# A change to a kernel

A Trainium2 kernel in raw Bass. Each change is traced through the code before it is run; then its result is given, and at the end why.

## The inputs

From the reference program:

~~~python
D_MODEL = 2048
BATCH = 1
SEQ = 256
DEPTH = 1
DEC_BATCH = 8
DEC_SEQ = 4
PAST_LEN = 1024
PAGE_SIZE = 128
MIX_WIDTH = D_MODEL
A_WIDTH = MIX_WIDTH // 2
A_GROUPS = 8
A_CH = A_WIDTH // A_GROUPS
A_CHUNK = 128
B_WIDTH = MIX_WIDTH - A_WIDTH
B_HEADS = 8
B_HEAD_DIM = B_WIDTH // B_HEADS
B_KV_HEADS = 2
B_GQA = B_HEADS // B_KV_HEADS
IDX_HEADS = 16
IDX_DIM = 64
TOPK_MAX = 256
Q_BLOCK = 128
REL_BUCKETS = 32
REL_MAX_DIST = 128
MEM_LEN = 256
MEM_HEADS = 4
MEM_HEAD_DIM = 128
MEM_WIDTH = MEM_HEADS * MEM_HEAD_DIM
N_GROUPS = 4
EXPERTS_PER_GROUP = 4
N_EXPERTS = N_GROUPS * EXPERTS_PER_GROUP
TOP_K_IN_GROUP = 2
EXPERT_FF = 512
EPS = 1e-6
IN_SIZES = (A_WIDTH, A_WIDTH, B_HEADS * B_HEAD_DIM, B_KV_HEADS * B_HEAD_DIM, B_KV_HEADS * B_HEAD_DIM, IDX_HEADS * IDX_DIM, IDX_DIM, IDX_HEADS)
IN_COLS = 2 * A_WIDTH + B_HEADS * B_HEAD_DIM + 2 * B_KV_HEADS * B_HEAD_DIM + IDX_HEADS * IDX_DIM + IDX_DIM + IDX_HEADS
kernel_name = 'hymba_gmlp_dsa_hmoe_decode_step'
~~~

The reference program's inputs, by name, type and shape:

~~~text
x_prompt: float32 [1, 256, 2048]
x_sample: float32 [8, 4, 2048]
cache_k: float32 [1, 80, 128, 2, 128]
cache_v: float32 [1, 80, 128, 2, 128]
cache_idx_k: float32 [1, 80, 128, 64]
cache_mem_k: float32 [1, 8, 256, 4, 128]
cache_mem_v: float32 [1, 8, 256, 4, 128]
page_table: int32 [8, 8]
mem_prompt: float32 [1, 256, 2048]
norm_mix: float32 [1, 2048]
w_in: float32 [1, 2048, 4688]
a_vnorm: float32 [1, 8, 128]
a_ws: float32 [1, 8, 128, 128]
a_b: float32 [1, 8, 128]
b_qnorm: float32 [1, 128]
b_knorm: float32 [1, 128]
rel_bias: float32 [32, 8]
w_out: float32 [1, 2048, 2048]
norm_mem: float32 [1, 2048]
mem_wq: float32 [1, 2048, 512]
mem_wk: float32 [1, 2048, 512]
mem_wv: float32 [1, 2048, 512]
mem_qnorm: float32 [1, 128]
mem_knorm: float32 [1, 128]
mem_wo: float32 [1, 512, 2048]
norm_ffn: float32 [1, 2048]
w_group: float32 [1, 2048, 4]
b_group: float32 [1, 4]
w_router: float32 [1, 2048, 16]
b_router: float32 [1, 16]
w_gate: float32 [1, 16, 2048, 512]
w_up: float32 [1, 16, 2048, 512]
w_down: float32 [1, 16, 512, 2048]
~~~

## The kernel

This version passes the check below. Parts that the changes do not touch are left out, as marked.

~~~python
import numpy as np
import concourse.bass as bass
from concourse import mybir
from contextlib import ExitStack
F32 = mybir.dt.float32
I32 = mybir.dt.int32
U32 = mybir.dt.uint32
ALU = mybir.AluOpType
ACT = mybir.ActivationFunctionType
AX = mybir.AxisListType
D = 2048
T = 256
NB, NS = 8, 4
R = NB * NS
NT = T + R
# ... lines 16 to 22 left out
NEXP, FF = 16, 512
CAP = 64
NOVF = 8
STRIP = 32
NLIGHT = 5
NEARLY = 2
NFIXED = 2
NFULL = NEXP - NLIGHT
PSTAR = NFULL - 1 + NEARLY
NBK = NFULL + (NLIGHT + 1) // 2
BSTAR = PSTAR - NEARLY // 2
NBLK = NBK + NOVF
EMPTY = 512
BIG = 1.0e30
TAKEN = -3.0e38
SCALE = 128.0 ** -0.5
ROWS = (128, 128, R)
CHUNKS = (9, 7, 8, 6, 4, 5, 2, 3, 0, 1)
TOPK_STEP = 9
# ... lines 42 to 48 stand in the diff
CONST_COLS["iota_t"] = (NCONST, NT)
BUCKET_COLS = NKEY + 384
def t5_bucket(dist):
    d = np.maximum(dist, 0)
    ratio = np.log(np.maximum(d, 1).astype(np.float32) / np.float32(16)) / np.float32(np.log(8.0))
    large = np.minimum(16 + (ratio * np.float32(16)).astype(np.int32), 31)
    return np.where(d < 16, d, large)
def shape_constants():
    c = np.zeros((128, NCONST + NT), np.float32)
    def put(name, a):
        at, w = CONST_COLS[name]
        c[:a.shape[0], at:at + w] = a
# ... lines 61 to 69 left out
    put("pick", np.concatenate([np.tile(np.eye(32, dtype=np.float32), (1, 8)), pick]))
# ... lines 71 to 74 left out
    r, s = np.ogrid[0:32, 0:4]
    put("newcausal", np.where(s <= r % 4, 0, -BIG).astype(np.float32))
    r, h, q = np.ogrid[0:128, 0:8, 0:4]
    put("relmask", ((r // 32 == q) & (h >= 0)).astype(np.float32).reshape(128, 32))
    put("tok", (p + 128 * np.arange(3)[None, :] - EMPTY).astype(np.float32))
    put("sub", (p % 16).astype(np.float32))
    put("page", (p // 16 == np.arange(8)[None, :]).astype(np.float32))
    put("iota_e", np.broadcast_to(np.arange(16), (128, 16)).astype(np.float32))
    put("iota_b", np.broadcast_to(np.arange(8), (128, 8)).astype(np.float32))
# ... lines 84 to 89 stand in the diff
        bu = t5_bucket(PAST + qq - np.arange(NKEY))
        bk[qq * 32 + bu, np.arange(NKEY)] = 1
    bu = t5_bucket(255 - np.arange(384))
    bk[bu, NKEY + np.arange(384)] = 1
    return c, bk
def decode_step(nc, consts, buckets, x_prompt, x_sample, cache_k, cache_v, cache_idx_k, cache_mem_k,
# ... lines 96 to 100 left out
    with ctx:
# ... lines 102 to 114 left out
        def early(w):
            at = cursor[0]
# ... lines 117 to 134 left out
        X = sb("X", 6144)
        hx = X[:, :].rearrange("p (t d) -> p t d", t=3)
# ... lines 137 to 145 left out
        C_ = NC[:, KT * NT:2 * KT * NT]
        mixT = C_[:, :].rearrange("p (k t) -> p k t", k=KT)
        memT = C_[:, 0:4096].rearrange("p (k t) -> p k t", k=KT)
        XNN = sb("XNN", 4400 + 2048)
        XN = XNN[:, 0:4400]
# ... lines 151 to 161 left out
        natS = sb("natS", 256)
        SQ = sb("SQ", 1024)
# ... lines 164 to 174 left out
        small = sb("small", 512)
        ids = sb("ids", 128, I32)
# ... lines 177 to 183 left out
        def cc(name, rows=128):
            at, w = CONST_COLS[name]
            return cst[0:rows, at:at + w]
        ident = cc("ident")
        PS = ctx.enter_context(nc.psum_tensor("PS", [128, 8, 512], F32))
# ... lines 189 to 192 left out
        def S(name):
            if name not in sems:
                sems[name] = ctx.enter_context(nc.semaphore(name))
            return sems[name]
# ... lines 197 to 199 left out
        ITEMS = [("in", c, win_v[:, :, c * 512:min(c * 512 + 512, w_in.shape[2])]) for c in CHUNKS[:6]]
# ... lines 201 to 205 left out
        NITEM = len(ITEMS)
# ... lines 207 to 234 left out
        RAW_ITEMS = (("in", 9), ("in", 7), ("in", 8))
# ... lines 236 to 324 left out
        gain_x = gcol[:, 48:64].rearrange("p (h i) -> p i h", h=2).unsqueeze(3).broadcast_to([128, 8, 2, CAP])
        sg, hid = C_[:, 2560:3072], C_[:, 3072:3584]
        hT = C_[:, 3584:3840].rearrange("p (f r) -> p f r", f=4)
        hTs = C_[:, 4416:4416 + 4 * STRIP].rearrange("p (f r) -> p f r", f=4)
        sg_star, hid_star = SQ[:, 0:256], SQ[:, 256:512]
        ysb = XN[:, 0:2048].rearrange("p (b x) -> p b x", b=2)
        tabS = sb("tabS", NBLK, U32)
        tabF = small[:, 256:256 + 3 * NBLK]
# ... lines 333 to 345 stand in the diff
            return p if p < NFULL - 1 else NFULL - 1 + (p - NFULL + 1) // 2 if p < PSTAR else BSTAR + (p - PSTAR) // 2 + (p > PSTAR)
        def hidden_of(p):
            return p + 1 + (p > PSTAR)
        def strips_before(p):
            return 2 * (p - NFULL + 1)
# ... lines 351 to 357 stand in the diff
        row_hot = SQ[:, 0:6 * CAP].rearrange("p (n r) -> p n r", n=6)
        hot0, rank0, passed0 = natS[:, 64:256].rearrange("p (t r) -> p t r", t=3), natS[:, 24:27], natS[:, 28:31]
        blk_tab = SQ[:, 6 * CAP:6 * (CAP + 3 * NBLK)].rearrange("p (n b) -> p n b", n=6)
        blk_tok, blk_wgt, blk_rs = (blk_tab[:, :, NBLK * i:NBLK * (i + 1)] for i in range(3))
        blk_hot = SQ[:, 6 * CAP + 18 * NBLK:6 * CAP + 24 * NBLK].rearrange("p (n b) -> p n b", n=6)
        MU = len(UNITS)
        UNITS_M = [(t, h, 256) for t in range(2) for h in range(4)]
        NLOT = NEXP * NL
# ... lines 366 to 372 stand in the diff
            v = route[:, r_at[0]:r_at[0] + w]
            r_at[0] += w
            return v if len(shape) == 1 else v.rearrange("p (t n) -> p t n", t=shape[0])
# ... lines 376 to 380 left out
        lower = SQ[:, 6 * CAP:6 * CAP + 256].rearrange("p (e f) -> p e f", e=16)
# ... lines 382 to 399 left out
        def item_normed(eng, n):
            done = [m for m in range(NITEM) if ITEMS[m][0] not in ("mv", "out", "mq") and ITEMS[m][:2] not in RAW_ITEMS]
            eng.wait_ge(S("normed"), done.index(n) + 1)
        def item_out(eng, n):
            if n in FOLDED:
                eng.wait_ge(S("misc_free"), groups_through(("fold", n)))
            else:
                eng.wait_ge(S("acc_out"), n + 1)
        def bc(ap, axis, shape):
            return ap.unsqueeze(axis).broadcast_to(shape)
        @block.sync
        def _(sp):
            for t in range(2):
                sp.dma_start(hx[:, t, :], x_prompt[0, t * 128:(t + 1) * 128, :]).then_inc(S(f"x_in{t}"), 16)
            sp.dma_start(hx[0:R, 2, :], x_sample.rearrange("b s d -> (b s) d")).then_inc(S("x_in2"), 16)
            n = 0
            for kind, c, wv in ITEMS + [("wo", c, wo_v[:, :, c * 512:(c + 1) * 512]) for c in range(4)]:
                if (kind, c) == ("out", 2):
                    rw = routeW.rearrange("p (k n) -> p k n", k=KT)
                    sp.wait_ge(S("routew_zero"), 1)
                    for cols, w in ((rw[:, :, 0:4], w_group), (rw[:, :, 4:20], w_router)):
                        sp.dma_start(cols, w[0].rearrange("(k p) n -> p k n", p=128)).then_inc(S("routew_in"), 16)
                    for cols, b in ((routeB[:, 0:4], b_group), (routeB[:, 4:20], b_router)):
                        sp.dma_start(cols, bass.AP(b.tensor, 0, [[0, 128], [1, b.shape[1]]])).then_inc(S("routew_in"), 16)
                if n == 0:
                    sp.dma_start(W80, wv).then_inc(S("w80_in"), 16)
                    n = 4
                    continue
                for q in range(4 if kind != "wo" else 1):
                    if n >= 2 * NSLOT:
                        sp.wait_ge(S("ring_free"), n - NSLOT + 1)
# ... lines 431 to 433 left out
                    if n == 9:
                        sp.wait_ge(S("x_laid_v"), 4)
                        sp.wait_ge(S("x_laid_a"), 8)
                        sp.dma_start(xts, C_).then_inc(S("xT_saved"), 16)
                        for t in range(2):
                            sp.dma_start(memX[:, t, :], mem_prompt[0, t * 128:(t + 1) * 128, :]).then_inc(S(f"mem_in{t}"), 16)
            sp.wait_ge(S("stored_in6"), 16 * 5)
            for e in range(NEXP):
                expert = e
                if e == NFIXED:
                    sp.wait_ge(S("hot_ready"), 3)
                if e >= NFIXED:
                    expert = sp.value_load(ids_order[:, e:e + 1], min_val=0, max_val=NEXP - 1)
                for i, (wv, part) in enumerate(LOTS):
                    lot = NL * e + i
                    sp.wait_ge(S("moe_free"), lot + 1)
                    if lot == 4:
                        sp.wait_ge(S("stored_mv0"), 16)
                    sp.dma_start(ring_at[lot % NRING], lot_of(wv, expert, part)).then_inc(S(f"moe_in{lot % NRING}"), 16)
            sp.wait_ge(S("route_ready"), 1)
            nov = sp.value_load(ids_nov, min_val=0, max_val=NOVF)
            sp.wait_ge(S("moe_free"), FREED)
            with sp.Fori(0, NOVF) as b:
                with sp.If(b < nov):
                    e = sp.value_load(ids[0:1, bass.ds(b + 91, 1)], min_val=0, max_val=NEXP - 1)
# ... lines 459 to 471 stand in the diff
            pool.wait_ge(S("misc_ready"), groups_through("memory_rows"))
            ik = cache_idx_k[0].rearrange("n (i r) d -> (n i) (r d)", r=8)
            ck = cache_k[0].rearrange("n (i r) c d -> (n i) (r c d)", r=8)
            cv = cache_v[0].rearrange("n (i r) c d -> (n i) (r c d)", r=8)
            def gather(out, table, b, done):
                nc.gpsimd.indirect_dma_start(out, None, table, bass.IndirectOffsetOnAxis(ap=gidx[:, b:b + 1], axis=0))\
                    .then_inc(S(done), 16)
# ... lines 479 to 512 left out
            for t in range(3):
                pool.wait_ge(S("row_out"), 4 * t + 4)
                pool.dma_start(nsc[t * 128:t * 128 + ROWS[t], :], hx[0:ROWS[t], t, :]).then_inc(S("n_out"), 16)
# ... lines 516 to 518 left out
            def block_rows(b, buf, done):
                nc.gpsimd.indirect_dma_start(xg[:, buf, :], None, nsc.rearrange("t (h d) -> (t h) d", h=2),
                                             bass.IndirectOffsetOnAxis(ap=tabS[:, b:b + 1], axis=0),
                                             bounds_check=2 * NT - 1, oob_is_err=False).then_inc(S(done), 16)
            for b in range(1, NBK):
                if b >= 2:
                    pool.wait_ge(S("xt_ready"), b - 1)
                block_rows(b, b % 2, f"xg_in{b % 2}")
            pool.wait_ge(S("route_ready"), 1)
            nov = pool.value_load(ids_nov, min_val=0, max_val=NOVF)
            for b in range(NOVF):
# ... lines 530 to 535 stand in the diff
            ring_n, misc = [0], [0]
            def acc(n, t):
                return PS[:, strip_bank(n) if t == 2 else 3 * (n % 2) + t, :]
            def first_rows():
# ... lines 540 to 563 left out
            def strips(lhs, q, n, ws, width, st, sp_):
# ... lines 565 to 606 left out
            def fold(n):
# ... lines 608 to 625 left out
            def done(last):
# ... lines 627 to 655 left out
            def index_pair(i):
# ... lines 657 to 660 left out
                banks = (group(), group())
# ... lines 662 to 681 left out
            def index_raw(j):
                pe.wait_ge(S("misc_free"), groups_through(("keys", 2 * j + 1)))
                banks = (group(), group())
# ... lines 685 to 915 left out
            for q in range(4):
                next_slot()
                pe.wait_ge(S("h_laid"), 4 * q + 4)
                for h in range(4):
# ... lines 920 to 927 left out
                    if (q, h) == (1, 2):
# ... lines 929 to 934 left out
                        mm(PS[:, 5, 2:2 + R], cc("ones"), sq_tmp[:, T:NT], start=False, stop=True).then_inc(S("h_sums"), 1)
# ... lines 936 to 1075 left out
            for x in range(2):
                for t in range(3):
                    for half in range(2):
                        at = half * 1024 + x * 512
                        last = mm(PS[64 * half:64 * half + 64, 2 + x, :], hot0[0:ROWS[t], t, :], hx[0:ROWS[t], t, at:at + 512],
                                  start=t == 0, stop=t == 2)
                last.then_inc(S("route_sum"), 1)
            keep_clock(1)
            def rows_t(k):
                for i in range(8):
# ... lines 1086 to 1094 stand in the diff
                                  ysb[rows, k, 512 * x:512 * x + 512], start=True, stop=True)
                    else:
                        for x in range(2):
                            last = mm(PS[32 * x:32 * x + 32, banks + half, :], slot_w[rows, k, T:NT],
                                      ysb[rows, k, 512 * x:512 * x + 512], start=True, stop=True)
                return last
            def combine_step(k, s):
                if s == 0:
                    if k < NFULL - 1:
# ... lines 1104 to 1114 stand in the diff
                pe.wait_ge(S("comb_free"), b * NCOMB_OV + (NCOMB_IN + s))
                for half in range(2):
                    rows = slice(64 * half, 64 * half + 64)
                    last = mm(PS[:, 6 + half, :], slot_w[rows, 0, TOKENS[s // 2]:TOKENS[s // 2] + 128],
                              ysb[rows, 0, 512 * (s % 2):512 * (s % 2) + 512], start=True, stop=True)
                last.then_inc(S("comb"), 1)
            def lots_of(landed, g):
                return [landed(2 * g + half).rearrange("p (k n) -> p k n", k=8) for half in range(2)]
# ... lines 1123 to 1153 left out
            def light_gate_up(x, sub, landed, between):
                for kt in range(KT):
                    if kt % 3 == 2:
                        between(kt // 3)
                    if kt % 8 == 0:
                        weights = lots_of(landed, kt // 8)
                    for c, last in enumerate(strip_products(x, sub, 2, weights, kt)):
                        if kt % 8 == 7 and c % 2:
                            last.then_inc(S("moe_free"), 1)
            def strip_hidden_t(src):
                for f in range(4):
                    for c in range(2):
                        rows = slice(64 + 32 * c, 96 + 32 * c)
# ... lines 1167 to 1183 stand in the diff
                    last = put(PS[:, bank, 64 * f:64 * f + 64], hid[64:128, f:FF:4], cst[64:128, 64:128])
                return last
            def down_products(bank, w, f):
                for x in range(2):
# ... lines 1188 to 1199 left out
            def star_down(landed):
                for q in range(2):
                    w = landed(4 + q).rearrange("p (f n) -> p f n", f=2)
                    for f in range(2 * q, 2 * q + 2):
                        down_products(4, w, f)
# ... lines 1205 to 1215 stand in the diff
                    lot = NL * p + i
                    pe.wait_ge(S(f"moe_in{lot % NRING}"), 16 * (lot // NRING + 1))
                    return ring_at[lot % NRING]
                return landed
# ... lines 1220 to 1226 left out
            block_rows_t(0)
            keep_clock(1)
            def tables(s):
# ... lines 1230 to 1238 stand in the diff
                if p == PSTAR:
                    pe.wait_ge(S("xt_laid"), BSTAR + 2)
                    star_gate_up(lots_at(p), gap(p))
                    pe.wait_ge(S("hidden"), PSTAR + 1)
                    hidden_t(2).then_inc(S("ht_ready"), 1)
                    combine_step(COMBINED_IN[p], 4)
                    pe.wait_ge(S("hidden"), PSTAR + 2)
                    strip_hidden_t(hid_star).then_inc(S("ht_ready"), 1)
                    pe.wait_ge(S("ht_laid"), PSTAR + 2)
# ... lines 1248 to 1250 left out
                if p < NFULL - 1:
# ... lines 1252 to 1254 left out
                    pe.wait_ge(S("hidden"), p + 1)
                    hidden_t().then_inc(S("ht_ready"), 1)
                    if p:
                        combine_step(p - 1, 4)
                    pe.wait_ge(S("ht_laid"), p + 1)
                    if p:
# ... lines 1261 to 1266 stand in the diff
                    block_rows_t(b + 1)
                pe.wait_ge(S("hidden"), hidden_of(p))
# ... lines 1269 to 1279 stand in the diff
                            with pe.If(o < nov):
                                def landed(i):
                                    lots = len(range(SPARE[i], NLOT, NRING))
# ... lines 1283 to 1286 left out
                                pe.wait_ge(S("xt_laid"), o + (NBK + 1))
                                gate_up(landed, lambda s: None)
                                pe.wait_ge(S("hidden"), o + (NEXP + 2))
                                hidden_t(2).then_inc(S("ht_ready"), 1)
                                pe.wait_ge(S("ht_laid"), o + (NEXP + 2))
                                down(landed, 0)
# ... lines 1293 to 1313 stand in the diff
            own = Chain(act, "act_step")
            misc = [0]
            act.dma_start(ident, consts[:, 0:128]).then_inc(S("ident_in"), 16)
            for i, g in enumerate((norm_mix, norm_mem, norm_ffn, norm_mix)):
# ... lines 1318 to 1320 left out
            def row_squares():
                for t in range(2):
# ... lines 1323 to 1325 left out
                    A(nT_[:, 0:D], hx[:, t, :], ACT.Square, accum_out=xss[:, t:t + 1]).then_inc(S("rowsq"), 1)
                for t in range(1, 3):
                    for q in range(4):
                        act.wait_ge(S("xr_ready"), 4 * t + q + 1)
                        rows = PS[:, (4 * t + q) % 8, :].rearrange("p (k t) -> p k t", k=4)[:, :, 0:ROWS[t]]
                        A(xT[:, 4 * q:4 * q + 4, t * 128:t * 128 + ROWS[t]], rows, ACT.Copy).then_inc(S("x_laid_a"), 1)
# ... lines 1332 to 1494 left out
            act.dma_start(relR, bass.AP(rel_bias.tensor, 0, [[0, 4], [8, 32], [1, 8]])).then_inc(S("rel_in"), 16)
            act.dma_start(ids[:, 16:80], bass.AP(page_table.tensor, 0, [[0, 128], [1, NB * NPAGE]])).then_inc(S("pt_in"), 16)
# ... lines 1497 to 1501 left out
            def bias_tables():
                bank = take()
                own(A(TOEP[0:8, :], bank[0:8, 0:384], ACT.Copy))
                A(biasSm[0:R, 1024:NKEY], bank[0:R, 384:388], ACT.Copy).then_inc(S("misc_free"), 1)
# ... lines 1506 to 1510 left out
            for i, g in ((0, b_qnorm), (1, b_knorm), (3, mem_knorm)):
                act.dma_start(gh[:, 128 * i:128 * i + 128], bass.AP(g.tensor, 0, [[0, 128], [1, 128]])).then_inc(S("gh_in"), 16)
            act.dma_start(gav[:, :], bass.AP(a_vnorm.tensor, 0, [[0, 128], [1, 1024]])).then_inc(S("gh_in"), 16)
            for j in range(4):
                act.dma_start(gavS[32 * j:32 * j + 32, :].rearrange("p (c d) -> p c d", c=2),
                              bass.AP(a_vnorm.tensor, 128 * j, [[0, 32], [512, 2], [1, 128]])).then_inc(S("gh_in"), 16)
            for c in range(2):
                for j in range(4):
                    act.dma_start(abS[32 * j:32 * j + 32, c:c + 1],
                                  bass.AP(a_b.tensor, 512 * c + 128 * j, [[0, 8], [1, 4], [1, 1]])).then_inc(S("ws_in"), 16)
                    act.dma_start(wsS[32 * j:32 * j + 32, 4 * c:4 * c + 4],
                                  bass.AP(a_ws.tensor, (4 * c + j) * 128 * 128, [[0, 8], [128, 4], [1, 4]])).then_inc(S("ws_in"), 16)
# ... lines 1523 to 1525 left out
            for n in range(N_OUT):
# ... lines 1527 to 1546 left out
                if n == 6:
                    act.wait_ge(S("toep_out"), 16)
                    act.dma_start(biasT, bass.AP(toep.tensor, 127, [[384, 128], [128 * 385, 8], [1, 256]])).then_inc(S("biasT_in"), 16)
# ... lines 1550 to 1566 left out
            for x in range(2):
# ... lines 1568 to 1571 left out
                for part in range(3):
# ... lines 1573 to 1575 left out
                    else:
                        A(PTs[0:R, x, 1024:1152], PS[0:R, 6 + g % 2, 0:128], ACT.Copy).then_inc(S("kt_free"), 1)
# ... lines 1578 to 1589 left out
            for k in range(KT):
                act.wait_ge(S("h_add"), k + 1)
                A(nT[:, k, :], hT1[:, k, :], ACT.Copy, scale=gcol[:, 16 + k:17 + k]).then_inc(S("h_laid"), 1)
# ... lines 1593 to 1609 left out
            for u in range(len(UNITS_M) + 4):
                if u < len(UNITS_M):
                    t, h, _ = UNITS_M[u]
                    act.wait_ge(S("unit_max"), MU + u + 1)
                    A(SQv[:, u % 4, :], PS[:, u % 2, 0:256], ACT.Exp, bias=st_neg[:, u % 4:u % 4 + 1],
                      scale=q_rs[:, 4 * t + h:4 * t + h + 1], accum_out=st_sum[:, u % 4:u % 4 + 1]).then_inc(S("unit_exp"), 1)
# ... lines 1616 to 1644 left out
            for k in range(KT):
                act.wait_ge(S("h_add"), KT + k + 1)
                A(nT2[:, k, :], hT2[:, k, :], ACT.Copy, scale=gcol[:, 32 + k:33 + k]).then_inc(S("h_laid"), 1)
# ... lines 1648 to 1650 left out
            def rows_out(g):
                t, q = g // 4, g % 4
                act.wait_ge(S("row_turned"), g + 1)
                A(hx[0:ROWS[t], t, 512 * q:512 * q + 512], PS[0:ROWS[t], q, :], ACT.Copy).then_inc(S("row_out"), 1)
# ... lines 1655 to 1662 left out
            def full_silu(p):
                at = 2 * NBLK + block_of(p)
                act.wait_ge(S("moe_free"), NL * p + NRING + 4)
                A(sg[64:128, :], PS[0:64, 2, :], ACT.Silu, scale=tabF[0:64, at:at + 1]).then_inc(S("silu"), 1)
# ... lines 1667 to 1669 left out
            def strip_hidden(n):
                act.wait_ge(S("ht_ready"), n)
                A(hTs, PS[:, 3, 0:4 * STRIP].rearrange("p (f r) -> p f r", f=4), ACT.Copy).then_inc(S("ht_laid"), 1)
            def strip_rows(b, sub, bank):
                act.wait_ge(S("comb"), NCOMB * (b - 1))
                for x in range(2):
                    last = A(ysb[64 + STRIP * sub:64 + STRIP * sub + STRIP, b % 2, 512 * x:512 * x + 512],
                             PS[64 + 32 * x:96 + 32 * x, bank, :], ACT.Copy)
                last.then_inc(S("y_strips"), 1)
            for p in range(NEXP):
                b, sub = block_of(p), sub_of(p)
# ... lines 1681 to 1683 left out
                elif p == PSTAR:
                    full_silu(p)
                    A(sg_star[64:128, :], PS[0:64, 3, 0:256], ACT.Silu,
                      scale=strips[0:64, 0, BSTAR + 2 - NFULL:BSTAR + 3 - NFULL]).then_inc(S("silu"), 1)
# ... lines 1688 to 1691 left out
                else:
                    act.wait_ge(S("moe_free"), NL * p + NRING + 4)
                    A(sg[64:128, 0:256], PS[0:64, 2, 0:256], ACT.Silu,
                      scale=strips[0:64, sub, b + 1 - NFULL:b + 2 - NFULL]).then_inc(S("silu"), 1)
                    strip_hidden(hidden_of(p))
                    if p < NEXP - 1:
                        act.wait_ge(S("moe_free"), NL * p + NRING + NL)
                        strip_rows(b, sub, 4 + sub)
            act.wait_ge(S("route_ready"), 1)
            nov = act.value_load(ids_nov, min_val=0, max_val=NOVF)
            with act.Fori(0, NOVF) as b:
                with act.If(b < nov):
                    act.wait_ge(S("moe_free"), b * NL + (FREED + 4))
                    act.wait_ge(S("ov_rs"), b + 1)
                    A(sg[64:128, :], PS[0:64, 2, :], ACT.Silu, scale=over_rs[0:64, :]).then_inc(S("silu"), 1)
# ... lines 1707 to 1713 stand in the diff
        def _(dve):
            V = nc.vector
            own = Chain(dve, "dve_step")
            V.memset(small[:, 160:166], 1.0).then_inc(S("x_cleared"), 1)
            own(V.memset(ones_row, 1.0))
            TT, TS, STT = V.tensor_tensor, V.tensor_scalar, V.scalar_tensor_tensor
            def rsqrt(y, x, total, scale, a):
                own(TS(x, total, scale, EPS, ALU.mult, ALU.add))
# ... lines 1722 to 1727 left out
            def first_rows():
# ... lines 1729 to 1749 left out
                for k in range(KT):
                    STT(nT[:, k, :], xT[:, k, :], gcol[:, k:k + 1], PS[:, 6, 0:NT], ALU.mult, ALU.mult).then_inc(S("n_laid"), 1)
# ... lines 1752 to 1764 left out
            def norm_item(n):
# ... lines 1766 to 1768 left out
                row = natS[:, b * 128:b * 128 + 128]
                if kind == "in" and c in (4, 5):
# ... lines 1771 to 1773 left out
                    group_norm(row.unsqueeze(1), 0, 1, gain.unsqueeze(1)).then_inc(S("normed"), 1)
# ... lines 1775 to 1777 left out
                elif c == 6:
# ... lines 1779 to 1782 left out
                    group_norm(row.unsqueeze(1), 0, 1, gain.unsqueeze(1)).then_inc(S("normed"), 1)
# ... lines 1784 to 1795 left out
                else:
                    dve.wait_ge(S("misc_free"), groups_through(("spatial", 0)))
                    own(TT(nat[:, b, :, :], nat[:, b, :, :], vn[:, :, c * 512:c * 512 + 512], ALU.mult))
                    TT(row, row, vnS[:, c, :], ALU.mult).then_inc(S("normed"), 1)
# ... lines 1800 to 1811 left out
            TS(gidx, gsum[:, 0:8], 16.0, cc("sub"), ALU.mult, ALU.add).then_inc(S("gidx_ready"), 1)
            dve.wait_ge(S("rel_in"), 16)
            TT(relX.rearrange("p (h q) -> p h q", h=8), bc(relR, 2, [128, 8, 4]),
               cc("relmask").rearrange("p (h q) -> p h q", h=8), ALU.mult).then_inc(S("rel_ready"), 1)
# ... lines 1816 to 1824 left out
            TT(Wz[:, 0:128].rearrange("p (j r) -> p j r", j=4), bc(wiM, 1, [128, 4, 32]),
               cc("wmask").rearrange("p (j r) -> p j r", j=4), ALU.mult).then_inc(S("wz_ready"), 1)
# ... lines 1827 to 1853 left out
            TT(workS[0:R, PAST:NKEY], PS[64:64 + R, 2, 0:NS], cc("newcausal", R), ALU.add).then_inc(S("scoreS"), 1)
# ... lines 1855 to 1865 left out
            TT(wsN, wsN, bc(cc("tril"), 1, [128, 8, 128]), ALU.mult).then_inc(S("ws_masked"), 1)
            dve.wait_ge(S("biasT_in"), 16)
            def own_unit(u):
# ... lines 1869 to 1879 left out
                TS(buf, buf, st_inv[:, u % 4:u % 4 + 1], None, ALU.mult).then_inc(S("unit_normed"), 1)
# ... lines 1881 to 1898 left out
            TT(maskS[:, PAST:NKEY], maskS[:, PAST:NKEY], cc("newcausal", R), ALU.add).then_inc(S("topkS"), 1)
# ... lines 1900 to 1911 left out
            def sample_probs(x):
# ... lines 1913 to 1915 left out
                TT(PN[:, x * 32:x * 32 + 32].rearrange("p (b s) -> p b s", b=8), bc(PB[:, x, PAST:NKEY], 1, [128, 8, 4]),
                   cc("newmask")[:, x * 32:x * 32 + 32].rearrange("p (b s) -> p b s", b=8), ALU.mult).then_inc(S("s_probs"), 1)
# ... lines 1918 to 1951 left out
            for h in range(4):
                dve.wait_ge(S("q_squared"), h + 1)
                TS(mqTv[:, h, :], PS[:, h, 0:NT], qcol, None, ALU.mult).then_inc(S("q_laid"), 1)
# ... lines 1955 to 1975 left out
            def mem_sample_norm():
                dve.wait_ge(S("m_exp"), 1)
                own(V.reciprocal(rx[:, 2:3], rx[:, 1:2]))
                TS(PBm, PBm, rx[:, 2:3], None, ALU.mult).then_inc(S("m_probs"), 1)
            for u in range(len(UNITS_M) + 1):
                if u < len(UNITS_M):
# ... lines 1982 to 1985 left out
                    at = slice(u % 4, u % 4 + 1)
# ... lines 1987 to 1992 left out
                if v >= 0:
                    at = slice(v % 4, v % 4 + 1)
                    dve.wait_ge(S("unit_exp"), MU + v + 1)
                    own(V.reciprocal(st_inv[:, at], st_sum[:, at]))
                    TS(SQv[:, v % 4, :], SQv[:, v % 4, :], st_inv[:, at], None, ALU.mult).then_inc(S("unit_normed"), 1)
# ... lines 1998 to 2034 left out
            chosen(AS[0:R, 2:3, :], slice(2, 3), R, 1.0, ALU.is_le).then_inc(S("picked"), 1)
# ... lines 2036 to 2052 left out
            TT(hot0, bc(cc("iota_r"), 1, [128, 3, CAP]), bc(rank0, 2, [128, 3, CAP]), ALU.is_equal).then_inc(S("hot_ready"), 1)
# ... lines 2054 to 2100 left out
            TT(blk_wgt, blk_hot, bc(w_tok, 2, [128, 6, NBLK]), ALU.mult).then_inc(S("hot_ready"), 1)
# ... lines 2102 to 2108 left out
            TS(tabS[:, :], PS[:, 7, 0:NBLK], 2.0, cc("half"), ALU.mult, ALU.add).then_inc(S("tab_ready"), 1)
            V.tensor_copy(tabF, PS[:, 7, 0:3 * NBLK]).then_inc(S("tab_ready"), 1)
# ... lines 2111 to 2114 left out
            def add_rows(s, banks=6):
                t, x = s // 2, s % 2
                if s < 4:
                    out = hx[:, t, :].rearrange("p (h x c) -> p h x c", h=2, x=2)[:, :, x, :]
                    return TT(out, out, PS[:, banks:banks + 2, :], ALU.add)
                for x in range(2):
                    out = hx[0:R, 2, :].rearrange("p (h x c) -> p h x c", h=2, x=2)[:, :, x, :]
                    last = TT(out, out, PS[32 * x:32 * x + 32, banks:banks + 2, :], ALU.add)
                return last
            def combined(k, steps):
# ... lines 2125 to 2130 stand in the diff
            own(TT(lo, bc(under[0:1, :], 1, [1, 8, 16]), bc(cc("iota_b", 1), 2, [1, 8, 16]), ALU.is_le))
            own(TT(hi, bc(upto[0:1, :], 1, [1, 8, 16]), bc(cc("iota_b", 1), 2, [1, 8, 16]), ALU.is_gt))
            own(TT(lo, lo, hi, ALU.mult))
            own(TT(lo, lo, bc(cc("iota_e", 1), 1, [1, 8, 16]), ALU.mult))
            own(V.tensor_reduce(r_own, lo, AXX, ALU.add))
            V.tensor_copy(ids_exp, r_own).then_inc(S("route_ready"), 1)
            for sub in range(2):
                for c in range(4):
# ... lines 2139 to 2144 stand in the diff
                dve.wait_ge(S("silu"), p + 1)
                at = 2 * NBLK + block_of(p)
                STT(hid[64:128, :], PS[64:128, 2, :], tabF[64:128, at:at + 1], sg[64:128, :],
                    ALU.mult, ALU.mult).then_inc(S("hidden"), 1)
            def full_rows(p):
                dve.wait_ge(S("moe_free"), NL * p + NRING + NL)
                V.tensor_copy(ysb[:, block_of(p) % 2, :], PSF[:, 2048:3072]).then_inc(S("y_out_psum"), 1)
            def strip_rows(b, sub, bank):
                for x in range(2):
                    last = V.tensor_copy(ysb[STRIP * sub:STRIP * sub + STRIP, b % 2, 512 * x:512 * x + 512],
                                         PS[32 * x:32 * x + 32, bank, :])
                last.then_inc(S("y_strips"), 1)
            def next_rows(b, x):
                dve.wait_ge(S("xt_ready"), b + 1)
                lay_rows(x).then_inc(S("xt_laid"), 1)
# ... lines 2160 to 2167 stand in the diff
                    if p:
                        combined(p - 1, (4,))
                    next_rows(p + 1, XT)
                    full_rows(p)
                elif p == PSTAR:
                    full_hidden(p)
                    dve.wait_ge(S("silu"), PSTAR + 2)
                    STT(hid_star[64:128, :], PS[64:128, 3, 0:256], strips[64:128, 0, BSTAR + 2 - NFULL:BSTAR + 3 - NFULL],
                        sg_star[64:128, :], ALU.mult, ALU.mult).then_inc(S("hidden"), 1)
                    combined(COMBINED_IN[p], (4,))
                    full_rows(p)
# ... lines 2179 to 2191 stand in the diff
                        strip_rows(b, sub, 4 + sub)
            nov = dve.value_load(ids_nov, min_val=0, max_val=NOVF)
            with dve.Fori(0, NOVF) as b:
                with dve.If(b < nov):
                    dve.wait_ge(S("xt_ready"), b + (NBK + 1))
                    lay_rows().then_inc(S("xt_laid"), 1)
                    slot_weights(0, tabF[:, bass.ds(b + NBK, 1)], tabF[:, bass.ds(b + (NBLK + NBK), 1)])
                    TS(over_rs, cc("ones")[:, 0:1], tabF[:, bass.ds(b + (2 * NBLK + NBK), 1)], None, ALU.mult).then_inc(S("ov_rs"), 1)
                    dve.wait_ge(S("silu"), b + (NEXP + 2))
                    STT(hid[64:128, :], PS[64:128, 2, :], over_rs[64:128, :], sg[64:128, :], ALU.mult, ALU.mult)\
                        .then_inc(S("hidden"), 1)
                    dve.wait_ge(S("moe_free"), b * NL + (FREED + NL))
                    V.tensor_copy(ysb[:, 0, :], PSF[:, 0:1024]).then_inc(S("y_out_psum"), 1)
                    for s in range(NCOMB_OV):
                        dve.wait_ge(S("comb"), b * NCOMB_OV + (NCOMB_IN + s + 1))
                        if s < 4:
                            last = add_rows(s)
                        else:
# ... lines 2210 to 2222 stand in the diff
        'b_group', 'w_router', 'b_router', 'w_gate', 'w_up', 'w_down']
_OUTS = [(1, T, D), (NB, NS, D), (1, 1, T, 2, 128), (1, 1, T, 2, 128), (1, 1, T, 64), (1, 1, 256, 4, 128),
         (1, 1, 256, 4, 128), (1, NB, NS, 2, 128), (1, NB, NS, 2, 128), (1, NB, NS, 64), (1, NB, NS, 8, 128)]
# ... lines 2226 to 2242 left out
~~~

## The check

Each version is built for the chip and then run in the instruction-level simulator with its race detector on. The run must end, and the outputs must be finite and agree with the reference within bounds. A version can fail by a data race, a semaphore race, a deadlock, NaN or inf, wrong values, a read of memory that it has not written, or a refusal by the build. The simulator fills memory that was never written with NaN and refuses most reads of bytes that still belong to an earlier tile. The race detector takes semaphore waits and drains, with what follows from them, as order. Queue order serves between TensorE's matmuls and transposes, except in the row-tile case below; on another engine it does not order a compute instruction's write after an earlier compute instruction's read, whatever the distance. It also counts as data races, when nothing orders them, two engines on one PSUM bank and 32-partition quadrant, reads included; two matmuls from different row tiles of one tiling mode into one bank and quadrant; and two Pool instructions in which different Q7 cores both read or both write the same 16 partitions, the cores being counted from each operand's start partition. A wait on an engine's compute instruction covers its earlier compute instructions. Most reads of SBUF or PSUM bytes last written under another tensor's name are refused, padding included.

## Change 1, to the kernel above

~~~diff
--- before.py
+++ after.py
@@ -42,7 +42,7 @@
 CONST_COLS, _at = {}, 0
 for _name, _w in (("ident", 128), ("tril", 128), ("rank", 128), ("ones", 128), ("causal", 128),
                   ("blk", 128), ("pick", 256), ("wmask", 128), ("newmask", 64), ("newcausal", 4),
-                  ("relmask", 32), ("tok", 3), ("sub", 1), ("page", 8), ("iota_e", 16), ("iota_b", 8), ("fold", 32), ("iota_r", 64), ("half", 1)):
+                  ("relmask", 32), ("tok", 3), ("sub", 1), ("page", 8), ("iota_e", 16), ("iota_b", 8), ("fold", 32), ("iota_r", 64), ("half", 1), ("quad", 1)):
     CONST_COLS[_name] = (_at, _w)
     _at += _w
 NCONST = _at
@@ -84,6 +84,7 @@
     put("iota_r", np.broadcast_to(np.arange(64), (128, 64)).astype(np.float32))
     put("iota_t", np.broadcast_to(np.arange(NT) - EMPTY, (128, NT)).astype(np.float32))
     put("half", ((p >= 64) + 2 * EMPTY).astype(np.float32))
+    put("quad", (p // 32 + 4 * EMPTY).astype(np.float32))
     put("fold", (p % 32 == np.arange(32)[None, :]).astype(np.float32))
     bk = np.zeros((128, BUCKET_COLS), np.float32)
     for qq in range(4):
@@ -333,13 +334,17 @@
         rnk, s32, l32, later = (small[:, 352 + 16 * i:368 + 16 * i] for i in range(4))
         strips = small[:, 416:424].rearrange("p (s b) -> p s b", s=2)
         over_rs = small[:, 490:491]
+        last_tab, last_at, last_out = small[:, 424:427], small[:, 428:429], small[:, 430:431]
+        last_hots = natS[:, 64:256].rearrange("p (i t r) -> p i t r", i=2, t=3)
+        last_hot = last_hots[:, 0, :, :]
+        last_rows = XN[:, 0:512]
+        ids_prompt, ids_sample = ids[:, 114:115], ids[:, 115:116]
         iota_t = gh[:, 0:NT]
         slot_w = C_[:, 3840:3840 + 2 * NT].rearrange("p (b t) -> p b t", b=2)
         NCOMB, NCOMB_OV = 5, 6
         KEYS_WITH_Q = 9
         TOKENS = (0, 128, NT - 128)
         ROW0 = NBK * CAP
-        LAST = [(t, x) for t in range(3) for x in range(2)]
         def sub_of(p):
             return p % 2
         def block_of(p):
@@ -351,7 +356,7 @@
         def rows_of(b):
             return XT2 if b == BSTAR + 1 else XT
         COMBINED_IN = {p: p - 1 for p in range(1, NFULL)}
-        COMBINED_IN.update({PSTAR: BSTAR - 1, PSTAR + 1: BSTAR, PSTAR + 2: BSTAR + 1})
+        COMBINED_IN.update({PSTAR: BSTAR - 1, PSTAR + 1: BSTAR, PSTAR + 2: BSTAR + 1, NEXP - 1: NBK - 1})
         ids_nov, ids_exp = ids[0:1, 90:91], ids[0:1, 91:91 + NOVF]
         ids_order = ids[0:1, 16:32]
         ids_slot, ids_blk = ids[:, 80:86], ids[:, 108:114]
@@ -366,7 +371,7 @@
         HELD = [(NLOT - 2 + i) % NRING for i in range(2)]
         SPARE = [i for i in range(NRING) if i not in HELD][:NL]
         FREED = NLOT + NRING - 2
-        NCOMB_IN = NCOMB * (NBK - 1)
+        NCOMB_IN = NCOMB * NBK
         r_at = [0]
         def r(*shape):
             w = int(np.prod(shape))
@@ -459,13 +464,11 @@
                     for i, (wv, part) in enumerate(LOTS):
                         sp.wait_ge(S("moe_free"), b * NL + (FREED - NL + i + 1))
                         sp.dma_start(ring_at[SPARE[i]], lot_of(wv, e, part)).then_inc(S(f"moe_in{SPARE[i]}"), 16)
-            for n, (t, x) in enumerate(LAST):
-                sp.wait_ge(S("y_ready"), n + 1)
-                y, row = (y_prompt, t * 128) if t < 2 else (y_sample, 0)
-                sp.dma_start(bass.AP(y.tensor, row * D + 512 * x, [[D, ROWS[t]], [1024, 2], [1, 512]]),
-                             hx[0:ROWS[t], t, :].rearrange("p (h x c) -> p h x c", h=2, x=2)[:, :, x, :])\
-                    .then_inc(S("y_stored"), 16)
-            sp.wait_ge(S("y_stored"), 16 * len(LAST))
+            sp.wait_ge(S("rows_final"), 1)
+            for t in range(3):
+                y = y_prompt[0, t * 128:(t + 1) * 128, :] if t < 2 else y_sample.rearrange("b s d -> (b s) d")
+                sp.dma_start(y, hx[0:ROWS[t], t, :]).then_inc(S("y_stored"), 16)
+            sp.wait_ge(S("y_stored"), 48)
         @block.gpsimd
         def _(pool):
             pool.wait_ge(S("gidx_ready"), 1)
@@ -530,6 +533,14 @@
                 with pool.If(nov > b):
                     pool.wait_ge(S("xt_ready"), NBK + b)
                     block_rows(NBK + b, 1, "ov_x")
+            pool.wait_ge(S("last_ids"), 1)
+            pool.wait_ge(S("y_stored"), 48)
+            pool.wait_ge(S("last_rows"), 2)
+            for y, at, rows in ((y_prompt[0].rearrange("t (c n) -> (t c) n", c=4), ids_prompt, 4 * T),
+                                (y_sample.rearrange("b s (c n) -> (b s c) n", c=4), ids_sample, 4 * R)):
+                nc.gpsimd.indirect_dma_start(y, bass.IndirectOffsetOnAxis(ap=at, axis=0), last_rows, None,
+                                             bounds_check=rows - 1, oob_is_err=False).then_inc(S("y_put"), 16)
+            pool.wait_ge(S("y_put"), 32)
         @block.tensor
         def _(pe):
             mm, tr = nc.tensor.matmul, nc.tensor.transpose
@@ -1086,9 +1097,9 @@
                     put = tr if i else mm
                     last = put(PS[:, i // 4, (i % 4) * 128:(i % 4) * 128 + 128], xg[:, k, i:D // 2:8], ident)
                 return last
-            def combine(k, s, banks):
+            def combine(k, s, banks, height=64):
                 for half in range(2):
-                    rows = slice(64 * half, 64 * half + 64)
+                    rows = slice(64 * half, 64 * half + height)
                     if s < 4:
                         t, x = s // 2, s % 2
                         last = mm(PS[:, banks + half, :], slot_w[rows, k, 128 * t:128 * t + 128],
@@ -1104,11 +1115,19 @@
                         pe.wait_ge(S("y_out_psum"), k + 1)
                     elif k == BSTAR:
                         pe.wait_ge(S("y_out_psum"), NFULL)
+                    elif k < NBK - 1:
+                        pe.wait_ge(S("y_strips"), 4 * (k - NFULL + 2 - (k > BSTAR)))
                     else:
-                        pe.wait_ge(S("y_strips"), 4 * (k - NFULL + 2 - (k > BSTAR)))
+                        pe.wait_ge(S("y_strips"), 2 * NLIGHT)
                 if NCOMB * k + s:
                     pe.wait_ge(S("comb_free"), NCOMB * k + s)
-                combine(k % 2, s, 6).then_inc(S("comb"), 1)
+                combine(k % 2, s, 6, 64 if k < NBK - 1 else STRIP).then_inc(S("comb"), 1)
+            def last_base():
+                pe.wait_ge(S("last_ids"), 1)
+                for t in range(3):
+                    for c in range(4):
+                        mm(PS[32 * c:32 * c + 32, 5, :], last_hot[0:ROWS[t], t, :], hx[0:ROWS[t], t, 512 * c:512 * c + 512],
+                           start=t == 0, stop=False)
             def combine_over(b, s):
                 if s == 0:
                     pe.wait_ge(S("y_out_psum"), b + (NFULL + 1))
@@ -1167,17 +1186,11 @@
                         last = mm(PS[64 * c:64 * c + 64, 3, STRIP * f:STRIP * f + STRIP], src[rows, f:256:4], cst[rows, rows],
                                   start=True, stop=True)
                 return last
-            def strip_down(bank, w, f):
+            def strip_down(bank, w, f, add=False):
                 for c in range(4):
                     last = mm(PS[32 * c:32 * c + 32, bank, :], hTs[:, f, :], w[:, f % 2, 512 * c:512 * c + 512],
-                              start=f == 0, stop=f == 3)
+                              start=f == 0 and not add, stop=f == 3)
                 return last
-            def last_combine(t, x, banks):
-                for half in range(2):
-                    rows = slice(64 * half, 64 * half + 64)
-                    last = mm(PS[0:ROWS[t], banks + half, :], slot_w[rows, (NBK - 1) % 2, t * 128:t * 128 + ROWS[t]],
-                              ysb[rows, (NBK - 1) % 2, 512 * x:512 * x + 512], start=True, stop=True)
-                last.then_inc(S("last_comb"), 1)
             def hidden_t(bank=3):
                 for f in range(4):
                     put = tr if f else mm
@@ -1205,11 +1218,11 @@
                     for f in range(2 * q, 2 * q + 2):
                         last = strip_down(1, w, f)
                     last.then_inc(S("moe_free"), 1)
-            def light_down(bank, landed, done):
+            def light_down(bank, landed, done, add=False):
                 for q in range(2):
                     w = landed(4 + q).rearrange("p (f n) -> p f n", f=2)
                     for f in range(2 * q, 2 * q + 2):
-                        last = strip_down(bank, w, f)
+                        last = strip_down(bank, w, f, add)
                     done(last, q)
             def lots_at(p):
                 def landed(i):
@@ -1230,9 +1243,17 @@
                 if s == 2:
                     pe.wait_ge(S("hot_ready"), 2)
                     slot_table(7, 0, 3 * NBLK).then_inc(S("route_sum"), 1)
+            def last_gap(s):
+                if s == 0:
+                    combine_step(NBK - 1, 4)
+                if s == 2:
+                    pe.wait_ge(S("comb_free"), NCOMB_IN)
+                    last_base()
             def gap(p):
                 if p == 0:
                     return tables
+                if p == NEXP - 1:
+                    return last_gap
                 return lambda s: combine_step(COMBINED_IN[p], s) if p in COMBINED_IN and s < 4 else None
             for p in range(NEXP):
                 b, sub = block_of(p), sub_of(p)
@@ -1261,6 +1282,9 @@
                         pe.wait_ge(S("y_out_psum"), p)
                     down(lots_at(p), between=(lambda: None) if p else (lambda: block_rows_t(1)))
                     continue
+                if p == NEXP - 1:
+                    for x in range(4):
+                        combine_step(NBK - 1, x)
                 light_gate_up(rows_of(b), sub, lots_at(p), gap(p))
                 if sub and b + 1 < NBK:
                     pe.wait_ge(S("y_strips"), strips_before(p))
@@ -1269,11 +1293,10 @@
                 strip_hidden_t(hid).then_inc(S("ht_ready"), 1)
                 if b + 1 == BSTAR and sub:
                     block_rows_t(BSTAR + 1)
-                if p in COMBINED_IN:
+                if p in COMBINED_IN and p < NEXP - 1:
                     combine_step(COMBINED_IN[p], 4)
                 if p == NEXP - 1:
                     pe.wait_ge(S("route_ready"), 1)
-                    pe.wait_ge(S("comb_free"), NCOMB_IN)
                     nov = pe.value_load(ids_nov, min_val=0, max_val=NOVF)
                     with pe.If(nov > 0):
                         with pe.Fori(0, NOVF) as o:
@@ -1293,21 +1316,12 @@
                                 for s in range(NCOMB_OV):
                                     combine_over(o, s)
                                 pe.wait_ge(S("comb_free"), o * NCOMB_OV + (NCOMB_IN + NCOMB_OV))
+                        last_base()
                 pe.wait_ge(S("ht_laid"), hidden_of(p))
                 if p < NEXP - 1:
                     light_down(4 + sub, lots_at(p), lambda last, q: last.then_inc(S("moe_free"), 1))
                 else:
-                    light_down(4 + sub, lots_at(p), lambda last, q: last.then_inc(S("y_last"), 1))
-            pe.wait_ge(S("y_strips"), 2 * (NLIGHT + 1))
-            for n, (t, x) in enumerate(LAST[:4]):
-                last_combine(t, x, 2 * n)
-            pe.wait_ge(S("y_ready"), 1)
-            for half in range(2):
-                rows = slice(64 * half, 64 * half + 64)
-                for x in range(2):
-                    last = mm(PS[32 * x:32 * x + 32, half, :], slot_w[rows, (NBK - 1) % 2, T:NT],
-                              ysb[rows, (NBK - 1) % 2, 512 * x:512 * x + 512], start=True, stop=True)
-            last.then_inc(S("last_comb"), 1)
+                    light_down(4 + sub, lots_at(p), lambda last, q: last.then_inc(S("y_last"), 1), add=True)
         @block.scalar
         def _(act):
             A = nc.scalar.activation
@@ -1707,7 +1721,7 @@
                     act.wait_ge(S("ht_ready"), b + (NEXP + 2))
                     A(hT, PS[:, 2, 0:256].rearrange("p (f r) -> p f r", f=4), ACT.Copy).then_inc(S("ht_laid"), 1)
             act.wait_ge(S("y_last"), 2)
-            strip_rows(NBK - 1, 1, 5)
+            A(last_rows[64:128, :], PS[64:128, 5, :], ACT.Copy).then_inc(S("last_rows"), 1)
             for name, count in stored:
                 act.wait_ge(S(name), count)
         @block.vector
@@ -2125,6 +2139,10 @@
                 for s in steps:
                     dve.wait_ge(S("comb"), NCOMB * k + s + 1)
                     add_rows(s).then_inc(S("comb_free"), 1)
+            for i in range(2):
+                own(TT(last_hots[:, i, :, :], row_hot[:, 3 * i:3 * i + 3, CAP - STRIP:CAP],
+                       bc(blk_hot[:, 3 * i:3 * i + 3, NBK - 1], 2, [128, 3, STRIP]), ALU.mult))
+            own(TT(last_hot, last_hot, last_hots[:, 1, :, :], ALU.add))
             own(TT(upto, under, extra, ALU.add))
             own(V.tensor_copy(ids_nov, upto[0:1, 15:16]))
             lo, hi = (ob.rearrange("p (b e) -> p b e", b=8) for ob in (own_lo, own_hi))
@@ -2139,6 +2157,15 @@
                     rows = 64 * (c // 2) + STRIP * sub
                     V.tensor_copy(strips[32 * c:32 * c + 32, sub, :],
                                   tabF[rows:rows + STRIP, 2 * NBLK + NFULL - 1:2 * NBLK + NBK])
+            for c in range(4):
+                rows = 64 * (c // 2) + STRIP
+                last = V.tensor_copy(last_tab[32 * c:32 * c + 32, :], tabF[rows:rows + STRIP, NBK - 1:3 * NBLK:NBLK])
+                own(last)
+            own(TT(last_tab[:, 2:3], last_tab[:, 2:3], last_tab[:, 1:2], ALU.mult))
+            own(TS(last_at, last_tab[:, 0:1], 4.0, cc("quad"), ALU.mult, ALU.add))
+            own(V.tensor_copy(ids_prompt, last_at))
+            own(TS(last_out, last_at, 4.0 * T, 8192.0, ALU.is_lt, ALU.mult))
+            STT(ids_sample, last_at, -4.0 * T, last_out, ALU.add, ALU.add).then_inc(S("last_ids"), 1)
             def block_weights(b):
                 slot_weights(b % 2, tabF[:, b:b + 1], tabF[:, NBLK + b:NBLK + b + 1])
             def full_hidden(p):
@@ -2160,8 +2187,8 @@
             for p in range(NEXP):
                 b, sub = block_of(p), sub_of(p)
                 if p in COMBINED_IN:
-                    combined(COMBINED_IN[p], range(4))
-                if p < NFULL - 1 or p == PSTAR or sub:
+                    combined(COMBINED_IN[p], range(4 if p < NEXP - 1 else 5))
+                if p < NFULL - 1 or p == PSTAR or p == NEXP - 2 or sub and b < NBK - 1:
                     block_weights(b)
                 if p < NFULL - 1:
                     full_hidden(p)
@@ -2179,13 +2206,14 @@
                     strip_rows(BSTAR + 1, 0, 1)
                 else:
                     dve.wait_ge(S("silu"), hidden_of(p))
-                    STT(hid[64:128, 0:256], PS[64:128, 2, 0:256], strips[64:128, sub, b + 1 - NFULL:b + 2 - NFULL],
-                        sg[64:128, 0:256], ALU.mult, ALU.mult).then_inc(S("hidden"), 1)
+                    scale = strips[64:128, sub, b + 1 - NFULL:b + 2 - NFULL] if p < NEXP - 1 else last_tab[64:128, 2:3]
+                    STT(hid[64:128, 0:256], PS[64:128, 2, 0:256], scale, sg[64:128, 0:256], ALU.mult, ALU.mult)\
+                        .then_inc(S("hidden"), 1)
                     if sub and b + 1 < NBK:
                         next_rows(b + 1, rows_of(b + 1))
                     if sub and b + 1 == BSTAR:
                         next_rows(BSTAR + 1, XT2)
-                    if p in COMBINED_IN:
+                    if p in COMBINED_IN and p < NEXP - 1:
                         combined(COMBINED_IN[p], (4,))
                     if p < NEXP - 1:
                         dve.wait_ge(S("moe_free"), NL * p + NRING + NL)
@@ -2210,13 +2238,12 @@
                             out = hx[0:R, 2, :].rearrange("p (h x c) -> p h x c", h=2, x=2)[:, :, s - 4, :]
                             last = TT(out, out, PS[96:128, 6:8, :], ALU.add)
                         last.then_inc(S("comb_free"), 1)
+                    dve.wait_ge(S("comb_free"), b * NCOMB_OV + (NCOMB_IN + NCOMB_OV))
+                    V.tensor_copy(last_out, last_at)
+            dve.wait_ge(S("comb_free"), NCOMB_IN)
+            V.tensor_copy(last_out, last_at).then_inc(S("rows_final"), 1)
             dve.wait_ge(S("y_last"), 2)
-            strip_rows(NBK - 1, 1, 5)
-            for n, (t, x) in enumerate(LAST):
-                dve.wait_ge(S("last_comb"), min(n, 4) + 1)
-                out = hx[0:ROWS[t], t, :].rearrange("p (h x c) -> p h x c", h=2, x=2)[:, :, x, :]
-                rows = PS[:, 2 * n:2 * n + 2, :] if t < 2 else PS[32 * x:32 * x + 32, 0:2, :]
-                TT(out, out, rows, ALU.add).then_inc(S("y_ready"), 1)
+            V.tensor_copy(last_rows[0:64, :], PS[0:64, 5, :]).then_inc(S("last_rows"), 1)
 _INS = ['x_prompt', 'x_sample', 'cache_k', 'cache_v', 'cache_idx_k', 'cache_mem_k', 'cache_mem_v', 'page_table',
         'mem_prompt', 'norm_mix', 'w_in', 'a_vnorm', 'a_ws', 'a_b', 'b_qnorm', 'b_knorm', 'rel_bias', 'w_out',
         'norm_mem', 'mem_wq', 'mem_wk', 'mem_wv', 'mem_qnorm', 'mem_knorm', 'mem_wo', 'norm_ffn', 'w_group',
~~~

### Trace

1. Hunks in order.
- Constants gain `quad`, one column, value p//32 + 2048.
- New views: `last_tab`, `last_at`, `last_out` in `small` 424 to 430; `last_hots` in `natS` 64:256; `last_rows` in `XN` 0:512; two columns of `ids`. `LAST` is dropped.
- `COMBINED_IN` gains 15→13, and `NCOMB_IN` becomes 5·14 = 70.
- SP stores three whole `hx` tiles after `rows_final`.
- Pool scatters `last_rows` into y.
- PE: `combine` gains a height; `last_base` fills bank 5; `strip_down` may accumulate; `last_combine` goes.
- ACT and DVE each evacuate half of bank 5; DVE builds the one-hot, indices and scale.

2. Constants: NFULL=11, PSTAR=12, BSTAR=11, NBK=14, NBLK=22. `block_of` gives 10, 10, 11, 12, 13, 13 for p=10..15. The star's strip and p=13 fill block 12. Expert 14 is strip 0 of block 13, and expert 15 is strip 1.

3. Can `y_strips` reach `2 * NLIGHT` = 10? Strips come from p=10, 11, the star strip, 13 and 14, each with one DVE and one ACT increment. That makes exactly 10, and p=15 adds none. The waits for k=10 and k=12 stay 4 and 8.

4. Does combining block 13 before p=15's products deadlock? PE step (13,0) waits for `comb_free` 65, the end of block 12, which DVE gives in p=14. Its `y_strips` wait needs p=14's `light_down`, already issued. DVE then runs `combined(13, range(5))`, waiting for `comb` 66..70. PE issues steps 0..3 before the gate, waiting for 65..68, and step 4 at gap s=0, waiting for 69. At s=2 it waits for 70, which DVE reaches before its `silu` wait. The order closes without a cycle.

5. Are the slot weights of block 13 ready? They are now written at p=14 (`p == NEXP - 2`) into `slot_w[:, 1]`. Block 11 was that half's last reader; DVE waited for its `comb` 60 in p=13. Block 12 uses half 0. PE sees the new weights through `y_strips` 10, since DVE's strip copy follows them. p=11 and p=13 still match `sub and b < NBK - 1`.

6. Height 32: rows 0:32 and 64:96 of `ysb[:, 1]` are exactly what `strip_rows(13, 0, 4)` writes. The two row tiles go to banks 6 and 7, never one bank. In step 4 the x halves are column tiles. Rows 32:64 and 96:128 are stale but not read.

7. Bank 5. Its last readers are p=13's strip copies, covered by `y_strips` 10. `last_base` starts each quadrant at t=0, then adds t=1 and t=2 (K=32, row tile 0). The four c outputs are different quadrants, so one clear does not erase another's bits; the Trainium skill's PSUM page puts the zero region at bank × written quadrant. The visible gate and up products use bank 2, transposes bank 3, and overflow banks 0, 1, 2, 6, 7. Then `start=f == 0 and not add` is False, so the down product adds to the base.

8. With overflow, is the base stale? `last_base()` stands again after the `Fori` inside `If(nov > 0)`, after PE waited for `comb_free` of the last taken trip. On the chip t=0 restarts the sum, so nothing is counted twice there. DVE's overflow additions to `hx` wait for a `comb` issued after the first `last_base`, so that read is ordered too.

9. One-hot. `last_hots` is 2·3·32 = 192 columns, which fits `natS` 64:256, over `hot0`. PE read `hot0` before it issued the slot table's matmuls, and DVE copies that table from bank 7 before the new writes; the wait itself is left out. Row slots 32..63 times block column 13 selects expert 15's strip. Summing i=0 and 1 assumes n = choice·3 + tile; the building of `row_hot` is left out. A token has expert 15 at most once. The products and sum are under `own`, and `last_ids` comes later on DVE, covering PE's read.
`row_hot` lies under `sg_star` and `hid_star`. Those are written at p=12, long after PE consumed DVE's later signals, and DVE's own reads are closed by `own`.

10. Table slice: `NBK - 1:3 * NBLK:NBLK` gives columns 13, 35, 57: token, weight, scale. It is three wide as `last_tab`. Partition 32c+r takes slot 32+r from either half. The product of columns 1 and 2 enters `hid` once. ACT's gate still uses only the inverse norm, as it should. Partitions 64:128 match the STT's PSUM and `sg` operands.

11. Indices. A filled slot holds token − 512, so `last_at` = 4·token + p//32. Token 0 gives 0..3; 255 gives 1020..1023; 256 gives 1024..1027; 287 ends at 1151. An empty slot gives 2048..2051. Prompt bound 1023 drops samples and empties. The sample index is `last_at` − 1024, plus 8192 for prompt: 0..127 kept, empties 1024..1027 dropped, prompts at least 7168. No index is negative or repeated, and all are exact in fp32.

12. `last_rows` overlays `ysb[:, 0, 0:512]`. Its readers are block 12 and overflow combines, both earlier on PE than `y_last`. ACT and DVE both wait for `y_last` 2, and through PE that also covers DVE's overflow writes under ACT's half. They read bank 5 in different quadrants and write different partitions.

13. Stores. `rows_final` rides a DVE copy after every overflow trip's own `comb_free` wait, so SP sees all `hx` additions. Three DMAs give 48, and Pool waits for all 48, plus both `last_rows` increments, before writing the same y rows. The scatters hit different tensors, and 32 is their full count. PE only reads `hx` beside the stores.

14. `last_out` is scratch overwritten late. The STT that read it is covered by DVE's wait on later `comb_free` increments. If overflow ran, the final copy follows the last trip's copy with only an already met wait between. That is write after write on DVE's queue, with identical bytes and no reader; the check's stated exclusion names a write after a read. It remains a small doubt, only with overflow.

15. Removed waits: `last_comb` and `y_ready` lose producers and consumers together in the printed lines. PE's old `comb_free` wait before overflow moved to gap s=2, earlier in the queue. Other users of `small` 424:431 and `ids` 114:116 are left out. The SBUF growth is one fp32 column.

16. Weighing: counts, banks, indices and ordering close. The riskiest new access is the scatter over rows SP has stored, closed by `pool.wait_ge(S("y_stored"), 48)`; next is the accumulation in bank 5. What remains is the choice order in `row_hot` and the copy pair of step 14. The forecast is a pass.

Verdict before the run: it passes the check (chance of passing: 80 in 100).

### Result

The version passed the check. It also gave the right result on a Trainium2 chip.

## Why change 1 passed

A near version failed with a data race:

~~~text
PsumBankConflict: PSUM bank conflict (core 0): Activation READ(PS) and the earlier DVE READ(PS) both use PSUM bank 5, partitions 0-31, and nothing orders them: the earlier instruction is DVE instruction #929 and engine Activation is only synchronized with DVE instructions through #927.
Prior Instruction I-7985 : DVE TensorCopy wait:S[y_last]>=2 out=[dt.float32@XNN_set:[[6448, 128], [1, 256]]] in=[dt.float32@PS_set+2560:[[4096, 128], [1, 256]]]  update:S[last_rows]++1
[cut]
~~~

From that version to this one:

~~~diff
--- before.py
+++ after.py
@@ -1722,5 +1722,5 @@
                     A(hT, PS[:, 2, 0:256].rearrange("p (f r) -> p f r", f=4), ACT.Copy).then_inc(S("ht_laid"), 1)
             act.wait_ge(S("y_last"), 2)
-            A(last_rows[:, 256:512], PS[:, 5, 256:512], ACT.Copy).then_inc(S("last_rows"), 1)
+            A(last_rows[64:128, :], PS[64:128, 5, :], ACT.Copy).then_inc(S("last_rows"), 1)
             for name, count in stored:
                 act.wait_ge(S(name), count)
@@ -2240,9 +2240,9 @@
                         last.then_inc(S("comb_free"), 1)
                     dve.wait_ge(S("comb_free"), b * NCOMB_OV + (NCOMB_IN + NCOMB_OV))
-                    own(V.tensor_copy(last_out, last_at))
+                    V.tensor_copy(last_out, last_at)
             dve.wait_ge(S("comb_free"), NCOMB_IN)
             V.tensor_copy(last_out, last_at).then_inc(S("rows_final"), 1)
             dve.wait_ge(S("y_last"), 2)
-            V.tensor_copy(last_rows[:, 0:256], PS[:, 5, 0:256]).then_inc(S("last_rows"), 1)
+            V.tensor_copy(last_rows[0:64, :], PS[0:64, 5, :]).then_inc(S("last_rows"), 1)
 _INS = ['x_prompt', 'x_sample', 'cache_k', 'cache_v', 'cache_idx_k', 'cache_mem_k', 'cache_mem_v', 'page_table',
         'mem_prompt', 'norm_mix', 'w_in', 'a_vnorm', 'a_ws', 'a_b', 'b_qnorm', 'b_knorm', 'rel_bias', 'w_out',
~~~

Both evacuations of bank 5 start from the same `wait_ge(S("y_last"), 2)`, and nothing orders Activation against DVE after it. Only the choice of partitions keeps them apart. Activation reads `PS[64:128, 5, :]` and DVE reads `PS[0:64, 5, :]`, so they share no 32-partition quadrant of the bank.

The near version split the same bank by columns: `PS[:, 5, 256:512]` for Activation and `PS[:, 5, 0:256]` for DVE. The printed DVE instruction reads at `PS_set+2560` (5 × 512, bank 5) over 128 partitions and 256 columns. The message reports both reads in bank 5, partitions 0-31, with nothing ordering them. Disjoint columns did not help. The rule comes from the check's text and the Trainium skill's PSUM page: bank × quadrant counts, reads included.

The same edit also dropped `own` around the copy to `last_out` in the overflow loop; the message does not involve that line.

Without an overflow trip, the other risks close in the code. The scatter waits for `y_stored` 48, both `last_rows` increments and `last_ids`. The base in bank 5 is started by `start=t == 0`, and the down products then add to it. `NCOMB_IN` is 5 × 14 = 70, matching the combine steps through block 13.

The trace in hindsight. The forecast was right. Step 12 decided it: the two readers of bank 5 use different quadrants, exactly what the near version lacked. Step 16 ranked the scatter and the accumulation above this place.

Step 11 is false in "No index is negative or repeated". Empty slots within one quarter share an index, 2048 + c for the prompt and 1024 + c for the samples. Both lie beyond the bounds 1023 and 127 and are dropped; only the indices kept are distinct.

The choice order in `row_hot` (step 9) was a guess on left-out lines; correct values now support it. The users of `small` and `ids` (step 15) were also unseen, and no fault appeared. The copy pair of step 14 drew no report, but whether an overflow trip ran is not printed, so that case stays open.

To carry over. When one PSUM bank's evacuation is shared between Activation and DVE after a common wait, check that the two reads are in different 32-partition quadrants; disjoint columns of the same quadrants still conflict.
